# A change to a kernel

A Trainium2 kernel in raw Bass. Each change is traced through the code before it is run; then its result is given, and at the end why.

## The inputs

From the reference program:

~~~python
D_MODEL = 1024
BATCH = 1
SEQ = 256
DEPTH = 2
EXPAND = 2
D_INNER = EXPAND * D_MODEL
N_MEM = 256
EPS = 1e-6
NEG = -1e30
BIG = 1e30
POOL_WINDOWS = (2, 4, 8, 16)
POOL_WIDTH = 3 * D_INNER // 8
POOL_GROUP = POOL_WIDTH // len(POOL_WINDOWS)
RET_HEADS = 4
RET_DK = 128
RET_DV = 192
RET_CHUNK = 128
ROPE_BASE = 10000.0
MEM_HEADS = 4
MEM_DH = 128
MEM_WIDTH = MEM_HEADS * MEM_DH
NSA_HEADS = 12
NSA_KV = 2
NSA_HPG = NSA_HEADS // NSA_KV
NSA_DH = 128
CMP_BLOCK = 32
CMP_STRIDE = 16
CMP_HIDDEN = 256
SLC_BLOCK = 64
SLC_TOPK = 8
WINDOW = 512
NSA_QBLOCK = 32
REL_BUCKETS = 32
REL_MAX_DIST = 128
EVEN_SPLITS = (POOL_WIDTH, RET_HEADS * RET_DK, RET_HEADS * RET_DK, RET_HEADS * RET_DV, MEM_WIDTH, D_INNER)
ODD_SPLITS = (NSA_HEADS * NSA_DH,) + (NSA_KV * NSA_DH,) * 6 + (3 * NSA_HEADS, MEM_WIDTH, D_INNER)
EVEN_COLS = sum(EVEN_SPLITS)
ODD_COLS = sum(ODD_SPLITS)
GRID_W = 64
NA_HEADS = 8
NA_HEAD_DIM = 64
NA_WIN_ROWS = 8
NA_WIN_COLS = 16
MLA_HEADS = 8
MLA_Q_RANK = 384
def setup_inputs(seed=0):
    out = dict(first_inputs(seed))
    for name, value in second_inputs(seed + 1).items():
        if name != "x":
            out[name + "_2"] = value
    return out
def setup_inputs(seed=0):
    import zlib
    import numpy as np
    out = dict(_drawn_inputs(seed))
    spreads = {}
    factors = {'mem_norm_g': 8.0,
     'od_cmp_pe': 3.039,
     'od_cmp_b1': 8.0,
     'norm_mix_2': 7.392,
     'na_rpb_2': 6.171,
     'mla_q_norm_2': 8.0,
     'mla_kv_norm_2': 8.0,
     'norm_moe_2': 3.784,
     'norm_ple_2': 178.154,
     'norm_final_2': 181.211}
    for name, (base, spread) in spreads.items():
        noise = np.random.default_rng([zlib.crc32(name.encode()), seed]).standard_normal(out[name].shape)
        drawn = base * np.exp(spread * noise) if base else spread * noise
        out[name] = __import__('jax').numpy.asarray(drawn.astype(out[name].dtype))
    for name, factor in factors.items():
        out[name] = (out[name] * factor).astype(out[name].dtype)
    return out
~~~

## The kernel

This version passes the check below. Parts that the changes do not touch are left out, as marked.

~~~python
from contextlib import ExitStack
import numpy as np
import concourse.bass as bass
from concourse import mybir
ALU = mybir.AluOpType
ACT = mybir.ActivationFunctionType
F32 = mybir.dt.float32
AX = mybir.AxisListType.X
P = 128
T = 256
TT = T // P
D = 1024
KC = D // P
EPS = 1e-6
NEG = -1e30
RING = 12
SLOT = 2048
RH, RDK, RDV = 4, 128, 192
HALFV = RDV // 2
MH = 4
NH, NKV, HPG = 12, 2, 6
CB, CS, NCMP = 32, 16, 15
BUCKETS = 32
WIN = (2, 4, 8, 16)
PAD = 16
CPAD = 32
BIASW = 384
LAYERS = 2
NAH, NAD = 8, 64
NADR, NADC = 15, 31
GRIDW = 64
MLH, MLN, MLR, MLV = 8, 64, 32, 64
QR, KVR = 384, 256
NE, CAP = 16, 32
NBIAS = 5 * NADC + GRIDW
GC_MEM, GC_EVEN, GC_ODD, GC_POOL, GC_B1, GC_L = 0, 8, 16, 24, 32, 36
GL = 29
# ... lines 38 to 40 left out
    cols = [np.eye(P, dtype=np.float32)]
    at = {"ident": (0, P)}
    def put(name, a):
        a = np.asarray(a, np.float32).reshape(P, -1)
        at[name] = (sum(c.shape[1] for c in cols), a.shape[1])
        cols.append(a)
    tok = np.arange(T).reshape(TT, P).T
# ... lines 48 to 56 left out
    first = np.arange(PAD)
# ... lines 58 to 82 left out
    def __init__(self, eng, sem):
        self.eng, self.sem, self.base, self.n, self.saved = eng, sem, 0, 0, []
    def link(self, ins):
        self.n += 1
        ins.then_inc(self.sem, 1)
        self.eng.wait_ge(self.sem, self.base + self.n)
    def enter(self, i, stride):
        self.saved.append((self.base, self.n, stride))
        self.base, self.n = self.base + self.n + i * stride, 0
    def leave(self, trips):
        base, n, stride = self.saved.pop()
        assert self.n == stride, ("steps of a loop's body", self.n, stride)
        self.base, self.n = base, n + trips * stride
class Ring:
    def __init__(self):
        self.n, self.extra, self.saved = 0, 0, []
    def next(self):
        n = self.n
        self.n += 1
        return n % RING, n // RING + 1 + self.extra, n
# ... lines 103 to 107 left out
        start, extra, units = self.saved.pop()
# ... lines 109 to 112 left out
    take = lambda: [fill.pop(0)] if fill else []
# ... lines 114 to 121 left out
EVEN = ([("norm", 0), ("normT", 0), ("norm", 1), ("uT", 0)] + proj("e_mk", 0) + [("normT", 1)]
        + proj("e_mk", 1) + proj("e_mv", 0) + [("bias", 0), ("uT", 1)] + proj("e_xq", 0, 1) + proj("e_mv", 1)
        + attention(MH, proj("e_gate", 8, 9) + proj("e_rq", 0, 1) + proj("e_rk", 0))
        + proj("e_rk", 1) + proj("e_rv", 0) + [("qkT", i) for i in range(4)] + proj("e_rv", 1, 2)
        + proj("e_za", 0)
        + [("RS", 0)] + proj("e_gate", 4) + [("RS", 1), ("RO", 0)] + proj("e_gate", 5)
# ... lines 128 to 131 left out
ODD = ([("norm", 2)] + proj("o_mk", 0, 1) + [("normT", 2)] + proj("o_mv", 0) + [("uT", 2)] + proj("o_xq", 0, 1) + proj("o_mv", 1)
       + attention(MH, proj("o_gate", 6, 7) + proj("o_kc", 0) + proj("o_vc", 0) + proj("o_ks", 0))
       + proj("o_kw", 0) + [("cmp", 0)] + proj("o_vs", 0) + [("cmpT", 0)] + proj("o_vw", 0) + proj("o_gl", 0)
       + proj("o_q", 0) + [("cmpO", 0)]
       + [("NS", 0)] + proj("o_q", 1)
       + [e for h, f in enumerate([("o_gate", 0), ("o_q", 2), ("o_gate", 1), ("o_q", 3), ("o_gate", 2), ("o_q", 4),
# ... lines 138 to 144 left out
LAYER = (proj("naq", 0, 1) + proj("nak", 0, 1) + proj("nav", 0, 1)
         + [(e[0], e[1]) if e[0] != "proj" else e for e in _NA[:-1]] + [("latent", 0)] + proj("gb", 0) + _NA[-1:]
         + [("LN", 0)] + proj("wq", 0, 1, 2, 3) + proj("wkv", 0, 1, 2, 3, 4, 5) + [("QT", i) for i in range(4)]
         + [(e[0], e[1] + NAH) if e[0] != "proj" else e for e in _ML]
         + [("pT", 0)] + proj("yb", 0, 1, 2, 3) + [("out", 2)])
PLE_W = proj("pw", 0, 1, 2, 3)
PLE_G = proj("pg", 0, 1, 2, 3)
FIRST_TASKS = [e[1:] for e in EVEN + ODD if e[0] == "proj"]
LAYER_TASKS = [e[1:] for e in LAYER + PLE_W + PLE_G if e[0] == "proj"]
PBANKS = 3
# ... lines 155 to 160 left out
    before = len(range(b, len(FIRST_TASKS), PBANKS))
    per = len(range(b, len(LAYER_TASKS), PBANKS))
    return k, b, before + k // PBANKS + 1 + l * per
OUT_ROWS = {0: [(1536 + 256 * i, P) for i in range(2)] + [(768 + 192 * i, HALFV) for i in range(4)]
            + [(192 * i, HALFV) for i in range(4)],
# ... lines 166 to 172 stand in the diff
        n = SHARE.get(name, 1)
# ... lines 174 to 181 left out
FIRST_UNITS = [u for e in EVEN + ODD for u in units_of(e)]
# ... lines 183 to 197 stand in the diff
        rpb_rows = nc.dram_tensor("rpb_rows", [LAYERS, P, NAH, NBIAS], F32, kind="Internal").ap()
        top = [0]
        def take(words):
            top[0] += words
            assert top[0] <= WORDS, top[0]
            return top[0] - words
        def view(off, rows, *dims, start=0):
            n = int(np.prod(dims))
            v = big[start:start + rows, off:off + n]
            if len(dims) == 1:
                return v
            names = "abcd"[:len(dims)]
            return v.rearrange(f"p ({' '.join(names)}) -> p {' '.join(names)}",
                               **{c: d for c, d in zip(names, dims)})
        def strided(off, rows, *dims):
            return bass.AP(big, off, [[WORDS, rows]] + [list(d) for d in dims])
# ... lines 214 to 220 stand in the diff
            o, n = at[name]
# ... lines 222 to 225 left out
        gl = view(take(GL), P, GL)
# ... lines 227 to 234 left out
        G_at = take(20 * T)
        G = view(G_at, P, 20, T)
        memx = view(G_at, P, TT, D)
        memT_at = take(KC * T)
        memT = view(memT_at, P, KC, T)
# ... lines 240 to 245 left out
        xq_at = take(3072)
        e_xq, e_mk, e_mv = (view(xq_at + 1024 * i, P, *d) for i, d in enumerate([(4, T), (4, T), (TT, 512)]))
        pooled = view(xq_at, HALFV, 8, T)
        rr_at = take(2048)
        rr = view(rr_at, P, 2, TT, 512)
# ... lines 251 to 258 stand in the diff
        gnr = view(gst + 32, P, 2, TT)
        rot = view(u_at, P, 2, TT, 4, 64)
        top[0] = arena
# ... lines 262 to 268 stand in the diff
        sx_at = take(3072)
        S_W = 528
        kvc = view(sx_at, P, 2, NKV, T)
        X_at = sx_at + 2 * NKV * T
        Xc = view(X_at, P, 2, CB, CPAD)
# ... lines 274 to 283 stand in the diff
        top[0] = memT_at
        na_at = take(3072)
        naq, nak, nav = (view(na_at + 1024 * i, P, *d) for i, d in enumerate([(4, T), (4, T), (TT, 512)]))
# ... lines 287 to 290 left out
        F_at = take(NAH * NBIAS)
# ... lines 292 to 304 stand in the diff
        prep = view(na_at + 512, P, TT, 4, CAP)
# ... lines 306 to 313 left out
        pT = view(B_at + 1536, P, TT, T)
# ... lines 315 to 319 left out
        consts_in, mem_in, x_in, rows_in, table_in = (sem(n) for n in ("consts_in", "mem_in", "x_in", "rows_in", "table_in"))
        decay_in, biasrow_out, biasT_in, finalg_in, lastg_in = (
# ... lines 322 to 327 stand in the diff
        norm_ss, norm_rstd, u_ready = sem("norm_ss"), sem("norm_rstd"), sem("u_ready")
        uT_psum, uT_ready = sem("uT_psum"), sem("uT_ready")
        proj_done = sem("proj_done")
        evict = [sem(f"evicted{b}") for b in range(PBANKS)]
        tanh_ready = sem("tanh_ready")
        sc_done, negmax, exp_done, recip_done = sem("scores_done"), sem("negmax"), sem("exp_done"), sem("recip_done")
        probs_ready, pT_psum, pT_ready, pv_done, pv_read = (
            sem(n) for n in ("probs_ready", "pT_psum", "pT_ready", "pv_done", "pv_read"))
# ... lines 336 to 340 left out
        pooled_ready = sem("pooled")
# ... lines 342 to 370 left out
        def wait_evicted(eng, l, name, i):
            _, b, n = task_at(l, name, i)
            eng.wait_ge(evict[b], n)
        def bank_of(l, name, i):
# ... lines 375 to 380 stand in the diff
            return j if l is None else 4 + j + 3 * l
        def normT_at(l, j):
            return j if l is None else 3 + j + 3 * l
# ... lines 384 to 398 left out
        G_OF = {"e_gate": lambda i: (HALFV, 2 * i) if i < 8 else (P, 16 + 2 * (i - 8)),
# ... lines 400 to 403 left out
        def _(sp):
# ... lines 405 to 409 left out
            o_off = dict(o_q=0, o_kc=1536, o_vc=1792, o_ks=2048, o_vs=2304, o_kw=2560, o_vw=2816, o_gl=3072,
                         o_xq=3108, o_gate=3620)
            l_off = dict(naq=0, nak=512, nav=1024, ql=1536, kvl=1920, kr=2176, ga=2208, gb=3232)
            def slot_view(s, rows, *dims):
# ... lines 414 to 426 stand in the diff
                name, i = unit[0], unit[1]
# ... lines 428 to 450 left out
                if unit == ("o_kc", 0):
                    wait_done(sp, None, "o_mv", 1)
                    g = a["final_g"]
                    sp.dma_start(finalg, bass.AP(g.tensor, 0, [[0, P], [1, D]])).then_inc(finalg_in, 16)
            def flat(m, *lead):
# ... lines 456 to 480 stand in the diff
                        tall_l(a["w_out_2"], l, D, 0, D, OUT_ROWS[2][unit[2]][0], 256)
                with sp.Fori(0, NE) as e:
# ... lines 483 to 487 left out
                    for half in range(2):
                        for fb in range(2):
                            src = flat(a["moe_w2_2"])[bass.ds(le * D, D), half * 512:(half + 1) * 512]
# ... lines 491 to 497 stand in the diff
            sp.dma_start(lastg, bass.AP(g.tensor, 0, [[0, P], [1, D]])).then_inc(lastg_in, 16)
# ... lines 499 to 502 left out
        def _(pe):
# ... lines 504 to 519 stand in the diff
            def tr(dst, src):
                rows = src.shape[0]
                return nc.tensor.transpose(dst, src, ident[0:rows, 0:rows])
            def norm_T(l, j):
                pe.wait_ge(u_ready, 2 * (normT_at(l, j) + 1))
                for b in range(4):
# ... lines 526 to 529 left out
# ... lines 530 to 574 stand in the diff
                        ins = U.mark(mm(bank[:, 0:384], lnq[:, kk, (i % 2) * P:(i % 2 + 1) * P], wv[:, kk, :],
# ... lines 576 to 590 left out
                elif name in ("ya", "yb"):
                    src = naT if name == "ya" else mlT
                    if name == "ya" and i == 0:
# ... lines 594 to 606 stand in the diff
# ... lines 607 to 659 left out
            def out_proj(l, j):
# ... lines 661 to 675 left out
# ... lines 676 to 681 stand in the diff
# ... lines 682 to 694 left out
            for j, plan in enumerate((EVEN, ODD)):
                kind = "eo"[j]
                P_, _ = (e_P, e_pT) if j == 0 else (o_P, o_pT)
# ... lines 698 to 974 left out
        def _(act):
# ... lines 976 to 994 left out
            def norm_in(l, j, src):
                wait_norm_src(act, l, j)
# ... lines 997 to 1002 stand in the diff
                    for k in (2 * b, 2 * b + 1):
                        A(dst[:, k, :], banks[4 + b][:, (k % 2) * T:(k % 2 + 1) * T], ACT.Copy,
                          scale=gains[:, k:k + 1]).then_inc(uT_ready, 1)
            def copy(dst, src, s):
                return A(dst, src, ACT.Copy).then_inc(s, 1)
            COPY = {
# ... lines 1009 to 1024 left out
            TANH = {"o_gl": lambda i, b: (gts, b[:, :, 0:3 * NH]),
                    "ga": lambda i, b: (G[:, 2 * i:2 * i + 2, :], b),
                    "gb": lambda i, b: (G[:, 8 + 2 * i:10 + 2 * i, :], b)}
            def evacuate(l, name, i):
                bank = bank_of(l, name, i)
                b = bank[:, :].rearrange("p (t c) -> p t c", t=2)
                if name in G_OF:
                    gi = GATES.index((name, i))
                    r = G_OF[name](i)[0]
                    wait_done(act, l, name, i)
                    if gi >= 2:
                        wait_evicted(act, l, *GATES[gi - 2])
                    A(th[0:r, gi % 2], b[0:r], ACT.Tanh, scale=0.5).then_inc(tanh_ready, 1)
                elif name in COPY:
                    wait_done(act, l, name, i)
                    if name == "e_za":
                        act.wait_ge(rows_clear, 3)
                        if i:
                            act.wait_ge(pooled_ready, i)
                    dst, src = COPY[name](i, b)
                    inc_evicted(A(dst, src, ACT.Copy), l, name, i)
                elif name in TANH:
                    wait_done(act, l, name, i)
                    dst, src = TANH[name](i, b)
                    inc_evicted(A(dst, src, ACT.Tanh, scale=0.5), l, name, i)
                elif name == "wq":
                    wait_done(act, l, name, i)
                    dst = Q[:, i % 2, 4 * (i // 2):4 * (i // 2) + 4, :]
                    inc_evicted(A(dst, bank[:, 0:384].rearrange("p (h c) -> p h c", h=4), ACT.Copy), l, name, i)
                elif name == "wkv":
                    wait_done(act, l, name, i)
                    if i % 3 < 2:
                        h0 = 4 * (i // 3) + 2 * (i % 3)
                        ins = A(KT[0:MLN, h0:h0 + 2, :], b[0:MLN], ACT.Copy)
                    else:
                        ins = A(mlv[:, :, 256 * (i // 3):256 * (i // 3) + 256], b, ACT.Copy)
                    inc_evicted(ins, l, name, i)
                elif name == "pg":
                    wait_done(act, l, name, i)
                    if i >= 2:
                        act.wait_ge(x_ple, TT + 4 * l + i - 1)
                    inc_evicted(A(th[:, i % 2], b, ACT.Tanh, scale=0.5), l, name, i)
# ... lines 1067 to 1074 left out
            def copy_pT(h, i, dst):
                act.wait_ge(pT_psum, i + 1)
                if not isinstance(i, int) or i >= 2:
# ... lines 1078 to 1084 stand in the diff
                    if what == "proj":
                        evacuate(None, *entry[1:])
                    elif what == "norm":
                        norm_in(None, h, NORM[h][0])
                        if h == 2:
                            act.wait_ge(biastile_out, 16)
                            act.dma_start(view(biasT_at, P, NH, BIASW), bias_tiles).then_inc(biasT_in, 16)
# ... lines 1092 to 1098 stand in the diff
                        rpb = a["na_rpb_2"]
# ... lines 1100 to 1142 left out
                    elif what == "NT":
# ... lines 1144 to 1150 left out
                        copy(view(pa + 768, NCMP, 256), banks[6][0:NCMP, 256:512], n_pT)
# ... lines 1152 to 1157 stand in the diff
                act.dma_start(rw, a["w_router_2"].rearrange("l d e -> (l d) e")[bass.ds(l * D, D), :]
# ... lines 1159 to 1169 stand in the diff
                    elif what == "T":
# ... lines 1171 to 1185 left out
                with act.Fori(0, NE) as e:
# ... lines 1187 to 1190 left out
                    A(mth, banks[5][:, 0:256], ACT.Tanh, scale=0.5).then_inc(th_ready, 1)
                    act.wait_ge(hT_psum, m + 1)
# ... lines 1193 to 1202 stand in the diff
        def _(dve):
# ... lines 1204 to 1210 left out
            def norm_rows(l, j, src):
                norm_stats(l, j, src)
                V.tensor_scalar(u[:, 1, :], src[:, 1, :], rstd[:, 1:2], None, ALU.mult).then_inc(u_ready, 1)
            def norm_cols(l, j, dst, gains):
                for b in (0, 1):
                    dve.wait_ge(uT_psum, 4 * normT_at(l, j) + b + 1)
                    V.tensor_tensor(dst[:, 2 * b:2 * b + 2, :], banks[4 + b][:, :].rearrange("p (k c) -> p k c", k=2),
                                    gains[:, 2 * b:2 * b + 2].unsqueeze(2).broadcast_to([P, 2, T]),
                                    ALU.mult).then_inc(uT_ready, 1)
                dve.wait_ge(uT_ready, 6 * (normT_at(l, j) + 1))
# ... lines 1221 to 1226 stand in the diff
                    V.scalar_tensor_tensor(out=x[:, t, :], in0=x[:, t, :], scalar=rstd[:, t:t + 1], in1=g,
# ... lines 1228 to 1237 left out
            def evacuate(l, name, i):
                evacuate_task(l, name, i)
                if name in G_OF or name in ("e_rq", "e_rk", "pool", "ya"):
                    wait_evicted(dve, l, name, i)
# ... lines 1242 to 1315 left out
            def add_out(l, j):
                for c in range(4):
                    dve.wait_ge(wout_done, 4 * out_at(l, j) + c + 1)
                    xs = x[:, c // 2, (c % 2) * 512:(c % 2 + 1) * 512]
# ... lines 1320 to 1326 stand in the diff
                        evacuate(None, *entry[1:])
                    elif what == "norm":
                        norm_rows(None, h, NORM[h][0])
                        if h == 0:
                            dve.wait_ge(setup_psum, 1)
                            V.tensor_copy(gT, banks[3][:, 0:GROWS]).then_inc(setup_sb, 1)
# ... lines 1333 to 1339 stand in the diff
                        dve.wait_ge(setup_sb, 3)
# ... lines 1341 to 1343 left out
                    elif what == "V":
                        dve.wait_ge(pv_done, h + MH * j + 1)
                        wait_evicted(dve, None, *(("e_gate", 8 + h // 2) if j == 0 else ("o_gate", 6 + h // 2)))
# ... lines 1347 to 1441 left out
            norm_last(None, 3, finalg, x_ple)
# ... lines 1443 to 1454 stand in the diff
                        dve.wait_ge(pT_psum, i - 1)
# ... lines 1456 to 1536 left out
                with dve.Fori(0, NE) as e:
# ... lines 1538 to 1553 left out
                    for half in range(2):
                        for t in range(TT):
                            dve.wait_ge(scattered, 4 * m + 2 * half + t + 1)
                            xs = x[:, t, half * 512:(half + 1) * 512]
# ... lines 1558 to 1566 stand in the diff
        @block.gpsimd
        def _(pool):
            g = nc.gpsimd
# ... lines 1570 to 1576 stand in the diff
                pool.wait_ge(norm_ss, 2 * (norm_at(l, j) + 1))
                if l is not None:
                    stand(pool)
                steps.link(g.tensor_scalar(ms, ss, 1.0 / D, EPS, ALU.mult, ALU.add))
                g.tensor_tensor(rstd, ms, neghalf[:, 0:2], ALU.pow).then_inc(norm_rstd, 1)
# ... lines 1582 to 1585 left out
            for j, plan in enumerate((EVEN, ODD)):
                for entry in plan:
# ... lines 1588 to 1596 left out
# ... lines 1597 to 1602 stand in the diff
                            steps.link(g.tensor_tensor(d_[:, :, PAD:], s_[:, :, PAD:], s_[:, :, PAD - w_:PAD - w_ + T],
# ... lines 1604 to 1621 left out
            with pool.Fori(0, LAYERS) as l:
# ... lines 1623 to 1651 left out
# ... lines 1652 to 1658 stand in the diff
# ... lines 1659 to 1664 left out
    consts, at, decay, hot = const_arrays()
# ... lines 1666 to 1673 left out
~~~

## The check

Each version is built for the chip and then run in the instruction-level simulator with its race detector on. The run must end, and the outputs must be finite and agree with the reference within bounds. A version can fail by a data race, a semaphore race, a deadlock, NaN or inf, wrong values, a read of memory that it has not written, or a refusal by the build. The simulator fills memory that was never written with NaN and refuses most reads of bytes that still belong to an earlier tile. The race detector takes semaphore waits and drains, with what follows from them, as order. Queue order serves between TensorE's matmuls and transposes, except in the row-tile case below; on another engine it does not order a compute instruction's write after an earlier compute instruction's read, whatever the distance. It also counts as data races, when nothing orders them, two engines on one PSUM bank and 32-partition quadrant, reads included; two matmuls from different row tiles of one tiling mode into one bank and quadrant; and two Pool instructions in which different Q7 cores both read or both write the same 16 partitions, the cores being counted from each operand's start partition. A wait on an engine's compute instruction covers its earlier compute instructions. Most reads of SBUF or PSUM bytes last written under another tensor's name are refused, padding included.

## Change 1, to the kernel above

~~~diff
--- before.py
+++ after.py
@@ -166,7 +166,9 @@
             1: [(128 * c, P) for c in (12, 14, 0, 2, 4, 6, 8, 10)],
             2: [(256 * i, P) for i in range(4)]}
 OUT_CHUNKS = {0: [16, 18, 8, 10, 12, 14, 0, 2, 4, 6], 1: [12, 14, 0, 2, 4, 6, 8, 10], 2: [0, 2, 4, 6]}
-SHARE = {"pool": 4, "wq": 2, "wkv": 3, "ya": 2, "yb": 2, "pw": 2}
+SHARE = {"pool": 4, "wq": 2, "wkv": 3, "ya": 2, "yb": 2}
+SPLIT = {"e_xq", "e_gate", "e_rq", "e_rk", "e_rv", "e_za", "o_xq", "o_gate", "o_q", "o_kc", "o_vc", "o_ks", "o_vs",
+         "o_kw", "o_vw", "o_gl", "naq", "nak", "nav", "ql", "kvl", "kr", "ga", "gb", "pg"}
 def units_of(entry):
     if entry[0] == "proj":
         name, i = entry[1:]
@@ -183,15 +185,61 @@
 LAYER_UNITS = [u for e in LAYER + PLE_W for u in units_of(e)]
 MOE_UNITS = 12
 PLE_UNITS = [u for e in PLE_G for u in units_of(e)]
-PER_LAYER = len(LAYER_UNITS) + NE * MOE_UNITS + len(PLE_UNITS)
+def slots_of(units, start=0):
+    at = {}
+    for u in units:
+        at[u] = start
+        start += 1 + (u[0] in SPLIT)
+    return at, start
+FIRST_AT, FIRST_SLOTS = slots_of(FIRST_UNITS)
+LAYER_AT, _n = slots_of(LAYER_UNITS)
+PLE_AT, PER_LAYER = slots_of(PLE_UNITS, _n + NE * MOE_UNITS)
+LAYER_AT.update(PLE_AT)
+SPLIT_FIRST = [u for u in FIRST_UNITS if u[0] in SPLIT]
+SPLIT_LAYER = [u for u in LAYER_UNITS + PLE_UNITS if u[0] in SPLIT]
+AHEAD = 2
+def with_splits(plan, at):
+    projs = [k for k, e in enumerate(plan) if e[0] == "proj"]
+    put = {}
+    for n, k in enumerate(projs):
+        name, i = plan[k][1:]
+        if name in SPLIT:
+            high = at[(name, i)] + 1
+            where = k
+            for m in range(n - 1, max(n - 1 - AHEAD, -1), -1):
+                u, v = plan[projs[m]][1:]
+                if m == 0:
+                    break
+                u, v = plan[projs[m - 1]][1:]
+                if high - at[(u, v // SHARE.get(u, 1))] > RING - 1:
+                    break
+                where = projs[m]
+            if n < AHEAD and at is not FIRST_AT:
+                where = 0
+            put.setdefault(where, []).append(("split", name, i))
+    out = []
+    for k, e in enumerate(plan):
+        out += put.get(k, []) + [e]
+    return out
+_FIRST = with_splits(EVEN + ODD, FIRST_AT)
+_cut = _FIRST.index(("out", 0)) + 1
+EVEN_PLAN, ODD_PLAN = _FIRST[:_cut], _FIRST[_cut:]
+LAYER_PLAN = with_splits(LAYER, LAYER_AT)
+PLE_PLAN = with_splits(PLE_G, PLE_AT)
+LAYER_HEAD = next(n for n, e in enumerate(LAYER_PLAN) if e[0] != "split")
+PLE_HEAD = next(n for n, e in enumerate(PLE_PLAN) if e[0] != "split")
 def build(nc, a, out, at):
     ctx = ExitStack()
     with ctx:
         def sem(name):
             return ctx.enter_context(nc.semaphore(name))
+        start = (nc.sbuf_base + 31) // 32 * 32
         ring = ctx.enter_context(nc.sbuf_tensor("ring", [P, RING * SLOT], F32))
         WORDS = 28500
         big = ctx.enter_context(nc.sbuf_tensor("big", [P, WORDS], F32))
+        R32 = mybir.dt.float32r
+        ring_r = nc.alloc_sbuf_tensor_at("ring_r", [P, RING * SLOT], R32, offset=start)
+        big_r = nc.alloc_sbuf_tensor_at("big_r", [P, WORDS], R32, offset=start + 4 * RING * SLOT)
         banks = [ctx.enter_context(nc.psum_tensor(f"bank{i}", [P, 512], F32)) for i in range(8)]
         scratch = nc.dram_tensor("bias_rows", [NH, 512], F32, kind="Internal").ap()
         bias_tiles = nc.dram_tensor("bias_tiles", [P, NH, BIASW], F32, kind="Internal").ap()
@@ -214,7 +262,11 @@
         x = view(take(TT * D), P, TT, D)
         u_at = take(TT * D)
         u = view(u_at, P, TT, D)
+        uT_at = top[0]
         uT = view(take(KC * T), P, KC, T)
+        take(KC * T)
+        uT_r, uTh_r = (big_r[:, v_at:v_at + KC * T].rearrange("p (k t) -> p k t", k=KC)
+                       for v_at in (uT_at, uT_at + KC * T))
         ncon = sum(n for _, n in at.values())
         con_at = take(ncon)
         def con(name):
@@ -251,8 +303,8 @@
         att = view(rr_at, P, 2, TT, T)
         on = view(rr_at + 1024, P, 2, TT, RDV)
         rv = view(take(TT * RH * RDV), P, TT, RH * RDV)
-        z_at = take(3 * 2 * (PAD + T))
-        zb = [view(z_at + i * 2 * (PAD + T), HALFV, 2, PAD + T) for i in range(3)]
+        z_at = take(2 * 2 * (PAD + T))
+        zb = [view(z, HALFV, 2, PAD + T) for z in (z_at, xq_at + 2048, z_at + 2 * (PAD + T))]
         decay = view(take(RH * T), P, RH, T)
         gst = take(2 * TT * 6 + 2 * TT * 2 + 8)
         gn6, gn2 = view(gst, P, 2, TT, 6), view(gst + 24, P, 2, TT, 2)
@@ -262,7 +314,7 @@
         qT_at = take(NH * T)
         qT = view(qT_at, P, NH, T)
         o_xq, o_mk, o_mv = (view(qT_at + 1024 * i, P, *d) for i, d in enumerate([(4, T), (4, T), (TT, 512)]))
-        ksw = view(take(2 * NKV * T), P, 2, NKV, T)
+        ksw = view(memT_at + D, P, 2, NKV, T)
         vsw_at = G_at + 16 * T
         vsw = view(vsw_at, P, 2, TT, NKV * P)
         biasT_at = take(NH * BIASW)
@@ -274,10 +326,10 @@
         hs = view(qT_at + 10 * T, P, 2, T)
         o_P, o_pT = view(X_at, P, 2, TT, T), view(u_at, P, 2, TT, T)
         npT = [u_at + 1024 * i for i in range(2)]
-        cz_at = take(4 * 64)
+        cz_at = sx_at + 4 * S_W
         cz, ct = view(cz_at, P, 4, 32), view(cz_at + 128, P, 4, 32)
-        kcmp = view(take(32), P, 32)
-        vcmp = view(take(256), NCMP, NKV, P)
+        kcmp = view(cz_at + 256, P, 32)
+        vcmp = view(cz_at + 288, NCMP, NKV, P)
         gts = view(take(TT * 3 * NH), P, TT, 3 * NH)
         nst = take(4 * 2 * 6)
         nnm, nsum, nrs, nfac = (view(nst + 12 * i, P, 2, TT, 3) for i in range(4))
@@ -292,13 +344,13 @@
         Fb = view(F_at, P, NAH, NBIAS)
         Q = view(F_at, P, TT, MLH, MLN + MLR)
         ql, kvl = view(take(TT * QR), P, TT, QR), view(take(TT * KVR), P, TT, KVR)
-        lnq, lnkv = view(take(3 * T), P, 3, T), view(take(2 * T), P, 2, T)
-        mlv = view(take(1024), P, TT, 512)
+        lnq, lnkv = view(take(3 * T), P, 3, T), view(G_at + 18 * T, P, 2, T)
+        mlv = view(na_at + 1024, P, TT, 512)
         naT = view(take(1024), P, 4, T)
         krr, krb = view(take(64), P, TT, MLR), view(take(64), P, TT, MLR)
         rp_at = take(4 * 128)
         rw = view(take(128), P, KC, NE)
-        ptile = view(take(512), P, TT, T)
+        ptile = view(G_at + 16 * T, P, TT, T)
         b_S, b_pT = view(u_at, P, 2, TT, T), view(u_at + 1024, P, 2, TT, T)
         xg = view(na_at, P, KC, CAP)
         comb = view(na_at + 256, P, T)
@@ -322,6 +374,8 @@
             sem(n) for n in ("decay_in", "biasrow_out", "biasT_in", "finalg_in", "lastg_in"))
         rpb_out, biastile_out = sem("rpb_out"), sem("biastile_out")
         side_in = sem("side_in")
+        lo_ready = sem("weights_low")
+        uTh_ready = sem("uT_high")
         units_in = [sem(f"unit_in{s}") for s in range(RING)]
         begun = sem("weights_begun")
         rows_clear, setup_psum, setup_sb = sem("rows_clear"), sem("setup_psum"), sem("setup_sb")
@@ -375,6 +429,23 @@
             return banks[task_at(l, name, i)[1]]
         def inc_evicted(ins, l, name, i):
             return ins.then_inc(evict[task_at(l, name, i)[1]], 1)
+        def slot_at(l, unit, second=False):
+            if l is None:
+                n = FIRST_AT[unit] + second
+                return n % RING, n // RING + 1, n - RING + 2 if n >= RING else None
+            n = FIRST_SLOTS + LAYER_AT[unit] + second
+            return n % RING, n // RING + 1 + l * (PER_LAYER // RING), n - RING + 2 + l * PER_LAYER
+        def split_at(l, unit):
+            return SPLIT_FIRST.index(unit) if l is None else \
+                len(SPLIT_FIRST) + SPLIT_LAYER.index(unit) + l * len(SPLIT_LAYER)
+        def words_of(name):
+            return KC * {"e_za": 2 * HALFV, "o_gl": 3 * NH, "ql": 192, "kr": MLR}.get(name, 256)
+        def width_of(name, i):
+            return KC * 2 * HALFV if name == "e_gate" and i < 8 else words_of(name)
+        def slot_words(s, n, words=ring):
+            return words[:, s * SLOT:s * SLOT + n]
+        def split_norm(l, j):
+            return j - 1 if l is None else 2 + j // 2 + 2 * l
         def att_at(l, h):
             return h if l is None else 2 * MH + h + l * (NAH + MLH)
         def norm_at(l, j):
@@ -414,13 +485,15 @@
                 v = ring[0:rows, s * SLOT:s * SLOT + int(np.prod(dims))]
                 return v.rearrange("p (a b) -> p a b", a=dims[0]) if len(dims) == 2 else \
                     v.rearrange("p (a b c) -> p a b c", a=dims[0], b=dims[1])
-            def load(src, rows, *dims):
+            def load(src, rows, *dims, split=False):
                 s, rnd, n = w.next()
                 if n >= RING:
                     sp.wait_ge(begun, n - RING + 2 + (rnd - n // RING - 1) * RING)
                 sp.dma_start(slot_view(s, rows, *dims), src).then_inc(units_in[s], 16)
+                if split:
+                    w.next()
             def tall(m, c0, n):
-                load(m[:, c0:c0 + n].rearrange("(k p) c -> p k c", p=P), P, KC, n)
+                load(m[:, c0:c0 + n].rearrange("(k p) c -> p k c", p=P), P, KC, n, split=name in SPLIT)
             def wide(m, r0, rows):
                 load(m[r0:r0 + 2 * rows, :].rearrange("(k p) c -> p k c", p=rows), rows, 2, D)
             for unit in FIRST_UNITS:
@@ -456,25 +529,26 @@
                 return m.rearrange("l e d f -> (l e d) f") if len(m.shape) == 4 else m.rearrange("l d f -> (l d) f")
             def rows_of(m, l, n, r0, rows, c0, cols):
                 return flat(m)[bass.ds(l * n + r0, rows), c0:c0 + cols]
-            def tall_l(m, l, n, c0, cols, r0=0, rows=None):
+            def tall_l(m, l, n, c0, cols, r0=0, rows=None, split=False):
                 rows = rows or n
-                load(rows_of(m, l, n, r0, rows, c0, cols).rearrange("(k p) c -> p k c", p=P), P, rows // P, cols)
+                load(rows_of(m, l, n, r0, rows, c0, cols).rearrange("(k p) c -> p k c", p=P), P, rows // P, cols,
+                     split=split)
             with sp.Fori(0, LAYERS) as l:
                 w.enter(l, PER_LAYER)
                 for unit in LAYER_UNITS:
                     name, i = unit[0], unit[1]
                     if name == "ql":
-                        tall_l(a["w_in_2"], l, D, l_off[name] + 192 * i, 192)
+                        tall_l(a["w_in_2"], l, D, l_off[name] + 192 * i, 192, split=True)
                     elif name == "kr":
-                        tall_l(a["w_in_2"], l, D, l_off[name], MLR)
+                        tall_l(a["w_in_2"], l, D, l_off[name], MLR, split=True)
                     elif name in l_off:
-                        tall_l(a["w_in_2"], l, D, l_off[name] + 256 * i, 256)
+                        tall_l(a["w_in_2"], l, D, l_off[name] + 256 * i, 256, split=True)
                     elif name == "wq":
                         tall_l(a["mla_wq_up_2"], l, QR, 384 * i, 384)
                     elif name == "wkv":
                         tall_l(a["mla_wkv_up_2"], l, KVR, 512 * i, 512)
                     elif name == "pw":
-                        tall_l(a["ple_w_2"], l, 256, 512 * i, 512)
+                        tall_l(a["ple_w_2"], l, 256, 256 * i, 256)
                     elif name in ("ya", "yb"):
                         tall_l(a["w_na_o_2"] if name == "ya" else a["w_mla_o_2"], l, 512, 512 * i, 512)
                     else:
@@ -491,7 +565,7 @@
                             load(src.rearrange("(j b p) c -> b p j c", b=2, p=P)[fb], P, 4, 512)
                     w.leave(NE)
                 for name, i in PLE_UNITS:
-                    tall_l(a["ple_gate_w_2"], l, D, 256 * i, 256)
+                    tall_l(a["ple_gate_w_2"], l, D, 256 * i, 256, split=True)
                 w.leave(LAYERS)
             sp.wait_ge(x_ready, 4 * (2 + LAYERS))
             g = a["norm_final_2"]
@@ -504,16 +578,25 @@
             mm = nc.tensor.matmul
             w = Ring()
             class Unit:
-                def __init__(s):
+                before = 1
+                def __init__(s, l=None, split=None):
                     s.slot, rnd, _ = w.next()
-                    pe.wait_ge(units_in[s.slot], 16 * rnd)
-                    s.first = True
+                    if split:
+                        pe.wait_ge(lo_ready, split_at(l, split) + 1)
+                        s.high = w.next()[0]
+                    else:
+                        pe.wait_ge(units_in[s.slot], 16 * rnd)
+                    s.first, s.step = True, Unit.before
+                    Unit.before = 2 if split else 1
                 def at(s, rows, *dims):
                     v = ring[0:rows, s.slot * SLOT:s.slot * SLOT + int(np.prod(dims))]
                     return v.rearrange("p (a b) -> p a b", a=dims[0])
+                def parts(s, n):
+                    return [slot_words(x_, KC * n, ring_r).rearrange("p (a b) -> p a b", a=KC) for x_ in (s.slot, s.high)]
                 def mark(s, ins):
                     if s.first:
-                        ins.then_inc(begun, 1)
+                        if s.step:
+                            ins.then_inc(begun, s.step)
                         s.first = False
                     return ins
             unit = [None]
@@ -530,45 +613,64 @@
                     ins.then_inc(uT_psum, 1)
             def wait_uT(l, j):
                 pe.wait_ge(uT_ready, 6 * (normT_at(l, j) + 1))
-            def feat(bank, wv, width, src, k_n, chunks=2):
+            def product(dst, terms, start, stop):
+                for n, (lhsT, rhs) in enumerate(terms):
+                    ins = unit[0].mark(mm(dst, lhsT, rhs, start=start and n == 0, stop=stop and n == len(terms) - 1))
+                return ins
+            def feat(bank, n, src, k_n, chunks=2, wv=None):
+                width = n // chunks
                 for c in range(chunks):
+                    cols = slice(c * width, (c + 1) * width)
                     for k in range(k_n):
-                        ins = unit[0].mark(mm(bank[0:width, c * T:(c + 1) * T], wv[:, k, c * width:(c + 1) * width],
-                                              src[:, k, :], start=k == 0, stop=k == k_n - 1))
+                        if src is uT:
+                            lo, hi = unit[0].parts(n)
+                            wh, wl, xh, xl = hi[:, k, cols], lo[:, k, cols], uTh_r[:, k, :], uT_r[:, k, :]
+                            terms = [(wh, xh), (wh, xl), (wl, xh)]
+                        else:
+                            terms = [((unit[0].at(P, k_n, n) if wv is None else wv)[:, k, cols], src[:, k, :])]
+                        ins = product(bank[0:width, c * T:(c + 1) * T], terms, k == 0, k == k_n - 1)
                 return ins
-            def tok(bank, wv, n, src, k_n, c0=0):
+            def tok(bank, n, src, k_n):
                 for t in range(TT):
+                    toks = slice(t * P, (t + 1) * P)
                     for k in range(k_n):
-                        ins = unit[0].mark(mm(bank[:, t * T:t * T + n], src[:, k, t * P:(t + 1) * P],
-                                              wv[:, k, c0:c0 + n], start=k == 0, stop=k == k_n - 1))
+                        if src is uT:
+                            lo, hi = unit[0].parts(n)
+                            wh, wl, xh, xl = hi[:, k, :], lo[:, k, :], uTh_r[:, k, toks], uT_r[:, k, toks]
+                            terms = [(xh, wh), (xl, wh), (xh, wl)]
+                        else:
+                            terms = [(src[:, k, toks], unit[0].at(P, k_n, n)[:, k, :])]
+                        ins = product(bank[:, t * T:t * T + n], terms, k == 0, k == k_n - 1)
                 return ins
             def project(l, name, i):
                 k, b, n = task_at(l, name, i)
                 if i % SHARE.get(name, 1) == 0:
-                    unit[0] = Unit()
+                    unit[0] = Unit(l, (name, i) if name in SPLIT else None)
+                    if l is not None and (name, i) == ("naq", 0):
+                        unit[0].step = 2
                 if not isinstance(n, int) or n > 1:
                     pe.wait_ge(evict[b], n - 1)
                 if name in ("o_mk", "o_mv", "pw"):
                     pe.wait_ge(x_ready, 4 * out_at(l, 2 if name == "pw" else 0) + b + 1)
                 bank, U = banks[b], unit[0]
                 if name in ("e_mk", "o_mk"):
-                    ins = feat(bank, U.at(P, KC, 256), P, memT, KC)
+                    ins = feat(bank, 256, memT, KC)
                 elif name in ("e_mv", "o_mv"):
-                    ins = tok(bank, U.at(P, KC, 256), 256, memT, KC)
+                    ins = tok(bank, 256, memT, KC)
                 elif name == "e_za" or (name == "e_gate" and i < 8):
-                    ins = feat(bank, U.at(P, KC, 2 * HALFV), HALFV, uT, KC)
+                    ins = feat(bank, 2 * HALFV, uT, KC)
                 elif name in ("e_rq", "e_rk", "e_rv", "o_vs", "o_vw", "nav", "kvl"):
-                    ins = tok(bank, U.at(P, KC, 256), 256, uT, KC)
+                    ins = tok(bank, 256, uT, KC)
                 elif name == "o_gl":
-                    ins = tok(bank, U.at(P, KC, 3 * NH), 3 * NH, uT, KC)
+                    ins = tok(bank, 3 * NH, uT, KC)
                 elif name == "ql":
-                    ins = tok(bank, U.at(P, KC, 192), 192, uT, KC)
+                    ins = tok(bank, 192, uT, KC)
                 elif name == "kr":
-                    ins = tok(bank, U.at(P, KC, MLR), MLR, uT, KC)
+                    ins = tok(bank, MLR, uT, KC)
                 elif name == "pool":
                     pe.wait_ge(pooled_ready, i + 1)
                     wv = U.at(HALFV, 8, 2 * HALFV)
-                    ins = feat(bank, wv[:, 2 * i:2 * i + 2, :], HALFV, pooled[:, 2 * i:2 * i + 2, :], 2)
+                    ins = feat(bank, 2 * HALFV, pooled[:, 2 * i:2 * i + 2, :], 2, wv=wv[:, 2 * i:2 * i + 2, :])
                 elif name == "wq":
                     wv = U.at(P, 3, 384)
                     for kk in range(3):
@@ -594,13 +696,13 @@
                         pe.wait_ge(pv_read, att_at(l, NAH - 1) + 1)
                     if name == "yb" and i == 0:
                         pe.wait_ge(pv_read, att_at(l, NAH + MLH - 1) + 1)
-                    ins = feat(bank, U.at(P, 4, 512)[:, :, (i % 2) * 256:(i % 2 + 1) * 256], P, src, 4)
+                    ins = feat(bank, 256, src, 4, wv=U.at(P, 4, 512)[:, :, (i % 2) * 256:(i % 2 + 1) * 256])
                 elif name == "pw":
-                    ins = tok(bank, U.at(P, 2, 512), 256, pT, 2, (i % 2) * 256)
+                    ins = tok(bank, 256, pT, 2)
                 elif name == "pg":
-                    ins = tok(bank, U.at(P, KC, 256), 256, uT, KC)
+                    ins = tok(bank, 256, uT, KC)
                 else:
-                    ins = feat(bank, U.at(P, KC, 256), P, uT, KC)
+                    ins = feat(bank, 256, uT, KC)
                 ins.then_inc(proj_done, 1)
             def scores(l, h, i, kind):
                 bank = banks[3 + h % 2]
@@ -676,6 +778,8 @@
                 n = len(OUT_ROWS[j])
                 for i, (_, rows) in enumerate(OUT_ROWS[j]):
                     U = Unit()
+                    if j == 1 and i == n - 1:
+                        U.step = 0
                     if j == 1 and i >= 2:
                         pe.wait_ge(n_y, 2 * (i - 2) + 2)
                     wv = U.at(rows, 2, D)
@@ -997,6 +1101,21 @@
                 A(u[:, 0, :], src[:, 0, :], ACT.Square, accum_out=ss[:, 0:1]).then_inc(norm_ss, 1)
                 act.wait_ge(norm_rstd, norm_at(l, j) + 1)
                 A(u[:, 0, :], src[:, 0, :], ACT.Copy, scale=rstd[:, 0:1]).then_inc(u_ready, 1)
+            def split(l, name, i):
+                unit = (name, i)
+                s0, rnd, _ = slot_at(l, unit)
+                s1, _, free = slot_at(l, unit, True)
+                act.wait_ge(units_in[s0], 16 * rnd)
+                if free is not None:
+                    act.wait_ge(begun, free)
+                n = width_of(name, i)
+                A(slot_words(s1, n, ring_r), slot_words(s0, n), ACT.Copy).then_inc(units_in[s1], 16)
+            def norm_high(l, j, gains):
+                for b in (2, 3):
+                    act.wait_ge(uT_psum, 4 * normT_at(l, j) + b + 1)
+                    for k in (2 * b, 2 * b + 1):
+                        A(uTh_r[:, k, :], banks[4 + b][:, (k % 2) * T:(k % 2 + 1) * T], ACT.Copy,
+                          scale=gains[:, k:k + 1]).then_inc(uTh_ready, 1)
             def norm_out(l, j, dst, gains):
                 for b in (2, 3):
                     act.wait_ge(uT_psum, 4 * normT_at(l, j) + b + 1)
@@ -1078,7 +1197,7 @@
                     act.wait_ge(pv_done, i - 1)
                 copy(dst[:, h % 2].rearrange("p t c -> p (t c)"), banks[5 + h % 2][:, :], pT_ready)
             NORM = {0: (memx, memT, gT[:, GC_MEM:]), 1: (x, uT, gT[:, GC_EVEN:]), 2: (x, uT, gT[:, GC_ODD:])}
-            for j, plan in enumerate((EVEN, ODD)):
+            for j, plan in enumerate((EVEN_PLAN, ODD_PLAN)):
                 P_, pT_ = (e_P, e_pT) if j == 0 else (o_P, o_pT)
                 for entry in plan:
                     what, h = entry[0], entry[1]
@@ -1092,7 +1211,12 @@
                     elif what == "normT":
                         if h == 0:
                             act.wait_ge(setup_sb, 2)
-                        norm_out(None, h, *NORM[h][1:])
+                        if h:
+                            norm_high(None, h, NORM[h][2])
+                        else:
+                            norm_out(None, h, *NORM[h][1:])
+                    elif what == "split":
+                        split(None, *entry[1:])
                     elif what == "bias":
                         act.wait_ge(setup_sb, 3)
                         act.dma_start(scratch, brow).then_inc(biasrow_out, 16)
@@ -1152,6 +1276,8 @@
             wait_norm_src(act, None, 3)
             A(u[:, 0, :], x[:, 0, :], ACT.Square, accum_out=ss[:, 0:1]).then_inc(norm_ss, 1)
             with act.Fori(0, LAYERS) as l:
+                for entry in LAYER_PLAN[:LAYER_HEAD]:
+                    split(l, *entry[1:])
                 norm_in(l, 0, x)
                 act.wait_ge(rpb_out, 16 * 2 * LAYERS)
                 act.dma_start(Fb, rpb_rows.rearrange("l p h n -> (l p) h n")[bass.ds(l * P, P)]).then_inc(side_in, 16)
@@ -1159,11 +1285,13 @@
                               .rearrange("(k p) e -> p k e", p=P)).then_inc(side_in, 16)
                 act.dma_start(ptile, a["p_2"].rearrange("l o t c -> (l o t) c")[bass.ds(l * T, T), :]
                               .rearrange("(k p) c -> p k c", p=P)).then_inc(side_in, 16)
-                norm_out(l, 0, uT, gl)
-                for entry in LAYER:
+                norm_high(l, 0, gl)
+                for entry in LAYER_PLAN[LAYER_HEAD:]:
                     what, h = entry[0], entry[1]
                     if what == "proj":
                         evacuate(l, *entry[1:])
+                    elif what == "split":
+                        split(l, *entry[1:])
                     elif what == "S":
                         na = h < NAH
                         exps(h, att_at(l, h), b_S, 1.0 if na else (MLN + MLR) ** -0.5, not na)
@@ -1193,10 +1321,15 @@
                     copy(hT, banks[7][:, 0:256], hT_ready)
                     act.wait_ge(down_done, 2 * m + 1)
                     copy(ob[:, 0:512], banks[5][:, :], ob_ready)
+                for entry in PLE_PLAN[:PLE_HEAD]:
+                    split(l, *entry[1:])
                 norm_in(l, 2, x)
-                norm_out(l, 2, uT, gl[:, 16:])
-                for entry in PLE_G:
-                    evacuate(l, *entry[1:])
+                norm_high(l, 2, gl[:, 16:])
+                for entry in PLE_PLAN[PLE_HEAD:]:
+                    if entry[0] == "split":
+                        split(l, *entry[1:])
+                    else:
+                        evacuate(l, *entry[1:])
             wait_norm_src(act, LAYERS, 0)
             A(u[:, 0, :], x[:, 0, :], ACT.Square, accum_out=ss[:, 0:1]).then_inc(norm_ss, 1)
         @block.vector
@@ -1221,6 +1354,30 @@
             def norm(l, j, src, dst, gains):
                 norm_rows(l, j, src)
                 norm_cols(l, j, dst, gains)
+            def norm_parts(l, j, gains):
+                base = 4 * normT_at(l, j)
+                for b in (0, 1):
+                    dve.wait_ge(uT_psum, base + b + 1)
+                    steps.link(V.tensor_tensor(uTh_r[:, 2 * b:2 * b + 2, :],
+                                               banks[4 + b][:, :].rearrange("p (k c) -> p k c", k=2),
+                                               gains[:, 2 * b:2 * b + 2].unsqueeze(2).broadcast_to([P, 2, T]), ALU.mult))
+                for k in range(KC):
+                    if k >= 4:
+                        dve.wait_ge(uTh_ready, 4 * split_norm(l, j) + k - 3)
+                    ins = V.scalar_tensor_tensor(
+                        out=uT_r[:, k, :], in0=banks[4 + k // 2][:, (k % 2) * T:(k % 2 + 1) * T],
+                        scalar=gains[:, k:k + 1], in1=uTh_r[:, k, :].bitcast(F32), op0=ALU.mult, op1=ALU.subtract)
+                    if k >= 2:
+                        ins.then_inc(uT_ready, 1)
+                dve.wait_ge(uT_ready, 6 * (normT_at(l, j) + 1))
+            def split(l, name, i):
+                unit = (name, i)
+                s0, _, _ = slot_at(l, unit)
+                s1, rnd, _ = slot_at(l, unit, True)
+                dve.wait_ge(units_in[s1], 16 * rnd)
+                n = width_of(name, i)
+                V.tensor_tensor(slot_words(s0, n, ring_r), slot_words(s0, n), slot_words(s1, n, ring_r).bitcast(F32),
+                                ALU.subtract).then_inc(lo_ready, 1)
             def norm_last(l, j, g, signal):
                 norm_stats(l, j, x)
                 for t in range(TT):
@@ -1320,7 +1477,7 @@
                     done(dve, V.scalar_tensor_tensor(out=xs, in0=banks[c][:, :], scalar=0.5, in1=xs, op0=ALU.mult,
                                                      op1=ALU.add), x_ready, 4 * out_at(l, j) + c + 1)
             NORM = {0: (memx, memT, gT[:, GC_MEM:]), 1: (x, uT, gT[:, GC_EVEN:]), 2: (x, uT, gT[:, GC_ODD:])}
-            for j, plan in enumerate((EVEN, ODD)):
+            for j, plan in enumerate((EVEN_PLAN, ODD_PLAN)):
                 for entry in plan:
                     what, h = entry[0], entry[1]
                     if what == "proj":
@@ -1333,7 +1490,12 @@
                             V.tensor_copy(view(peT_at, P, 64), banks[3][:, P:P + 64]).then_inc(setup_sb, 1)
                             dve.wait_ge(setup_sb, 2)
                     elif what == "normT":
-                        norm_cols(None, h, *NORM[h][1:])
+                        if h:
+                            norm_parts(None, h, NORM[h][2])
+                        else:
+                            norm_cols(None, h, *NORM[h][1:])
+                    elif what == "split":
+                        split(None, *entry[1:])
                     elif what == "bias":
                         dve.wait_ge(setup_psum, 2)
                         V.tensor_copy(brow, banks[3][0:NH, :]).then_inc(setup_sb, 1)
@@ -1443,12 +1605,17 @@
             with dve.Fori(0, LAYERS) as l:
                 steps.enter(l, STEPS_LAYER)
                 done(dve, V.tensor_copy(gl, gT[:, bass.ds(GC_L + l * GL, GL)]), gl_ready, l + 1)
-                norm(l, 0, x, uT, gl)
-                for entry in LAYER:
+                for entry in LAYER_PLAN[:LAYER_HEAD]:
+                    split(l, *entry[1:])
+                norm_rows(l, 0, x)
+                norm_parts(l, 0, gl)
+                for entry in LAYER_PLAN[LAYER_HEAD:]:
                     what, h = entry[0], entry[1]
                     i = att_at(l, h) if what in "STV" else None
                     if what == "proj":
                         evacuate(l, *entry[1:])
+                    elif what == "split":
+                        split(l, *entry[1:])
                     elif what == "S" and h < NAH:
                         dve.wait_ge(nabias, NAH * l + h + 1)
                         dve.wait_ge(sc_done, i + 1)
@@ -1558,9 +1725,15 @@
                             V.tensor_tensor(xs, banks[2 * t + half][:, :], xs, ALU.add).then_inc(x_acc, 1)
                             dve.wait_ge(x_acc, 4 * m + 2 * half + t + 1)
                     steps.leave(NE)
-                norm(l, 2, x, uT, gl[:, 16:])
-                for entry in PLE_G:
-                    evacuate(l, *entry[1:])
+                for entry in PLE_PLAN[:PLE_HEAD]:
+                    split(l, *entry[1:])
+                norm_rows(l, 2, x)
+                norm_parts(l, 2, gl[:, 16:])
+                for entry in PLE_PLAN[PLE_HEAD:]:
+                    if entry[0] == "split":
+                        split(l, *entry[1:])
+                    else:
+                        evacuate(l, *entry[1:])
                 steps.leave(LAYERS)
             dve.wait_ge(lastg_in, 16)
             norm_last(LAYERS, 0, lastg, y_out)
@@ -1570,7 +1743,7 @@
             steps = Steps(pool, g_step)
             g.memset(grow, 0.0).then_inc(rows_clear, 1)
             g.memset(table, 1.0).then_inc(rows_clear, 1)
-            g.memset(view(z_at, HALFV, 6, PAD + T)[:, :, 0:PAD], 0.0).then_inc(rows_clear, 1)
+            g.memset(view(z_at, HALFV, 4, PAD + T)[:, :, 0:PAD], 0.0).then_inc(rows_clear, 1)
             pool.wait_ge(consts_in, 16)
             neghalf = con("neghalf")
             def norm(l, j):
@@ -1597,6 +1770,8 @@
                     elif entry[1:2] == ("e_za",):
                         i = entry[2]
                         wait_evicted(pool, None, "e_za", i)
+                        if i == 0:
+                            steps.link(g.memset(zb[1][:, :, 0:PAD], 0.0))
                         s_, w_ = zb[0], 1
                         for n in range(i + 1):
                             d_ = zb[1 + n % 2]
@@ -1652,7 +1827,7 @@
                 norm(l, 2)
                 steps.leave(LAYERS)
             norm(LAYERS, 0)
-STEPS_LAYER, POOL_LAYER = 67, 5
+STEPS_LAYER, POOL_LAYER = 71, 5
 _INS = ["x", "mem", "norm_g", "final_g", "mem_norm_g", "rel_bias", "ev_w_in", "ev_pool_w", "ev_pool_scale",
         "ev_w_mem_kv", "ev_w_out", "od_w_in", "od_cmp_pe", "od_cmp_w1", "od_cmp_b1", "od_cmp_w2", "od_w_mem_kv",
         "od_w_out", "p_2", "norm_mix_2", "w_in_2", "na_rpb_2", "mla_q_norm_2", "mla_wq_up_2", "mla_kv_norm_2",
~~~

### Trace

1. The hunks, in order.
- `SHARE` drops `pw`; `SPLIT` names the units that take two ring slots; `with_splits` adds `split` entries.
- `ring_r` and `big_r` are new float32r tensors at `start` and `start + 4 * RING * SLOT`, over `ring` and `big`.
- A second `take(KC * T)`; `uT_r` and `uTh_r` are views of `big_r`.
- `zb`, `ksw`, `cz`, `kcmp`, `vcmp`, `lnkv`, `mlv`, `ptile` move onto bytes of other buffers.
- New semaphores `lo_ready`, `uTh_ready`; index helpers `slot_at`, `split_at`, `split_norm`.
- SP: `load` skips a slot for split units; `pw` becomes four loads of 256 columns.
- PE: `Unit` waits on `lo_ready`, `begun` steps by 0, 1 or 2, three matmuls per `k`.
- ACT: `split`, `norm_high`. DVE: `norm_parts`, `split`.
- Pool: memsets of the pads; `STEPS_LAYER` 67 to 71.

2. Placement of the aliases. `ring` holds 12 × 2048 × 4 = 98304 bytes and `big` 28500 × 4 = 114000 bytes, 212304 in all, unchanged, and the aliases add none. `big_r` starts at `start + 98304`, which is where `big` lies if it follows `ring` directly. Both offsets are multiples of 4, as a 4-byte dtype needs. The extra 2048 words meet `assert top[0] <= WORDS`; the other `take` lines are left out, so the total cannot be formed.

3. Names on the `uT` bytes. Are they read under the name that wrote them? ACT writes `uTh_r[:, k, :]` for k = 4..7, DVE writes `uTh_r[:, 2 * b:2 * b + 2, :]` for k = 0..3 and `out=uT_r[:, k, :]` for all k. Readers are `uTh_r[:, k, :].bitcast(F32)` and the PE terms `xh, xl`, all views of `big_r`. Every `src is uT` path goes to `uT_r` and `uTh_r`. The norm with j = 1 in the layer loop is in lines left out. In the printed lines the names agree.

4. Names on the ring slots. SP writes slot s0 as `ring`. ACT reads `slot_words(s0, n)` as `ring` and writes `slot_words(s1, n, ring_r)`. DVE reads s0 as `ring`, reads s1 as `ring_r`, writes s0 as `ring_r`. PE reads both through `parts`, as `ring_r`, `KC * n` words. For `o_gl` that is 8 × 36 = 288 words and `words_of` gives 288; for `ql` 1536 both; for `kr` 256 both; for `e_gate` i < 8 and `e_za` 1536 both. Widths match.

5. The order inside one split. ACT waits `units_in[s0] >= 16 * rnd` and increments `units_in[s1]` by 16; DVE waits on that before it overwrites s0, so ACT's read of s0 is finished. PE waits `lo_ready >= split_at + 1`. First slots: `e_mk` 0 and 1, `e_mv` 0 take 0, 1, 2; `e_xq` 0 takes 3 and 4; `e_xq` 1 takes 5 and 6; `e_mv` 1 takes 7; `e_gate` 8 takes 8 and 9; `e_gate` 9 takes 10 and 11; `e_rq` 0 takes n = 12 and 13, slots 0 and 1 in round 2. `units_in[4]` has ACT as incrementer in round 1 and may have a DMA later. The Trainium skill, "Trainium Kernel Development and Optimization", lists 16 for DMA semaphores and 1 for compute semaphores; whether a shared one is refused, the Trainium skill does not say. This stays open.

6. `begun` as a release. Each first matmul adds the slot count of the unit before. Values: 1, 2, 3 after slots 0, 1, 2; `e_xq` 0 adds 1, giving 4; `e_xq` 1 adds 2, giving 6. The load of n = 12 waits for 2: unit 1 has begun, so unit 0 is finished, since matmuls complete in program order. ACT's write of n = 13 waits for 3, after unit 1. n = 15 waits for 5 and n = 16 for 6; both are met when `e_xq` 1 begins, after `e_xq` 0. The value jumps from 4 to 6, and only one increment crosses 5. At the loop entry `U.step = 0` and `step = 2` on `naq` 0 keep the sum: the last `out` unit omits 1 and `naq` 0 adds 2. On trip l = 1 the 2 is the last `pg`. A release is only delayed, never early.

7. Step count. `norm_parts` adds two `steps.link` calls and runs twice per layer: 67 + 4 = 71, as the constant says.

8. `uT_ready` and `uTh_ready`. DVE increments for k = 2..7, six per norm, matching `6 * (normT_at + 1)`. `split_norm` gives 0, 1 for the first part and 2, 3, 4, 5 for (l, j) = (0,0), (0,2), (1,0), (1,2). ACT adds four per call in that sequence. The counts agree.

9. PSUM banks in the split norm, first met at `("normT", 1)`. Before, DVE read banks 4 and 5 and ACT banks 6 and 7. Now `norm_parts` reads `banks[4 + k // 2]` for all k. With `split_norm` = 0: k = 4 waits `uTh_ready >= 1` and reads bank 6, columns 0:256; k = 5 waits 2; k = 6 waits 3 and reads bank 7; k = 7 waits 4. ACT's `norm_high` issues k = 4 (bank 6, 0:256), k = 5 (bank 6, 256:512), k = 6, k = 7 (bank 7), each adding 1.

10. Is DVE's k = 4 read ordered against ACT's k = 5 read? Value 1 comes from ACT's k = 4 instruction and covers only that and earlier ones. ACT's k = 5 instruction follows with no wait, since `act.wait_ge(uT_psum, ...)` stands outside the inner loop, and it waits on nothing from DVE. Both touch bank 6 on all 128 partitions, so all four quadrants. The other DVE waits before it, on `uT_psum` and its own steps, say nothing of ACT's k = 5. The Trainium skill, "PSUM — Partial Sum Buffer", states that a ScalarE read and a VectorE read on one bank and quadrant collide even at disjoint columns. The check counts this pair, reads included. The same holds for DVE k = 6 (wait 3) against ACT k = 7 on bank 7. No line orders either pair.

11. Moved buffers, briefly. `zb[1]` at `xq_at + 2048` covers `e_mv`; 544 words fit in its 1024, and its pad is cleared at `e_za` 0, after attention in the plan. `cz_at = sx_at + 2112`, and `vcmp` ends at 2112 + 288 + 256 = 2656, inside 3072 but over `Xc` (1024 to 3072); the ordering lines are left out. `ksw`, `mlv`, `ptile`, `lnkv` likewise depend on omitted lines. All of these come later than step 10.

12. Weighing. The build points of steps 2 and 5 cannot be decided from the printed lines. Names, counts and ring releases close. The unordered pair of step 10 follows from the printed waits on every schedule and arrives at the first split norm, before any moved buffer is used. The version is expected to fail there with a PSUM bank conflict between ScalarE and VectorE.

Verdict before the run: it fails with a data race (chance of passing: 7 in 100).

### Result

The version failed with a data race.

~~~text
PsumBankConflict: PSUM bank conflict (core 0): DVE READ(bank6) and the earlier Activation READ(bank6) both use PSUM bank 6, partitions 0-31, and nothing orders them: the earlier instruction is Activation instruction #30 and engine DVE is only synchronized with Activation instructions through #29.
Prior Instruction I-5981 : ACT Activation out=[dt.float32r@big_r_50_set+7424:[[28500, 128], [1, 256]]] in=[dt.float32@bank6_set+256:[[512, 128], [1, 256]], 0, dt.float32@big_set+9110:[[28500, 128], [1, 1]], 0] func=ActivationFunctionType.Copy  update:S[uT_high]++1
Current Instruction I-7110 : DVE TensorScalarPtr wait:S[uT_high]>=1 out=[dt.float32r@big_r_50_set+5120:[[28500, 128], [1, 256]]] in=[dt.float32@bank6_set:[[512, 128], [1, 256]], dt.float32@big_set+9109:[[28500, 128], [1, 1]], dt.float32@big_r_50_set+7168:[[28500, 128], [1, 256]]] op0=AluOpType.mult reverse0=False op1=AluOpType.subtract reverse1=False apply_transpose=False is_tensor_scalar_addr=False is_scalar_tensor_tensor=True is_tensor_tensor_scan=False negate_second_output=False  update:S[uT_ready]++1
~~~

## Trying a fix

Step 10 found it: DVE's k = 4 read of bank 6 waits only for uT_high>=1, while Activation #30 reads columns 256:512 of bank6 and DVE is synchronized through #29. One repair is to count both ACT reads per bank; bank 7 needs a repair too.

~~~diff
--- before.py
+++ after.py
@@ -1364,5 +1364,5 @@
                 for k in range(KC):
                     if k >= 4:
-                        dve.wait_ge(uTh_ready, 4 * split_norm(l, j) + k - 3)
+                        dve.wait_ge(uTh_ready, 4 * split_norm(l, j) + 2 * (k // 2) - 2)
                     ins = V.scalar_tensor_tensor(
                         out=uT_r[:, k, :], in0=banks[4 + k // 2][:, (k % 2) * T:(k % 2 + 1) * T],
~~~

For k = 4 and 5 the wait is now base + 2, for k = 6 and 7 base + 4, so ACT has finished both reads of a bank before DVE enters it. ACT waits on nothing from DVE between its four copies, so no deadlock arises, and no increment or step count changes. The risk lies behind this fault: moved buffers, ring slots shared by DMA and ACT increments, and the loop's releases, whose ordering lines are partly left out. Chance of passing: 70 in 100.

The patched version passed the check.

The run confirms the cure: with the waits at 2 and 4 above the base, the check accepts both banks and the rest of the change; the patched version was not run on a chip. It gives up only the overlap of VectorE's k = 4 and k = 6 reads with ScalarE's k = 5 and k = 7 reads. The repeated waits at k = 5 and k = 7 add no order. Bank 7's half was not tested alone.

## Why change 1 failed

The deciding rule is in the check and in the Trainium skill, "PSUM — Partial Sum Buffer": two engines on one bank and quadrant collide, read against read and at disjoint columns too. In the passing kernel `norm_cols` kept VectorE on banks 4 and 5 and `norm_out` kept ScalarE on banks 6 and 7. On a chip the overlap, where it occurs, raises `PSUM_COLLISION` and mostly gives readers wrong data, by that page's measurements; not run here.

The trace in hindsight. Step 10 decided it; step 9 supplied the wait values. One remark in step 12 is false: the pair does not come before any moved buffer is used, since Pool's memset at its start, over `view(z_at, HALFV, 4, PAD + T)`, already clears the pad of `zb[2]`, which the change moves to `z_at + 2 * (PAD + T)`. The verdict does not rest on it. The second pair that step 10 named, on bank 7, was not reported, and the patched version closes it with the wait for 4. The patched version differs from the failing one only in the wait line, so the check accepts the space total of step 2, the increment by 16 from ScalarE on `units_in` in step 5, and the moved buffers of step 11. Steps 2, 3 and 11 rested partly on left-out lines, and the slot numbers of steps 5 and 6 on `proj`, `attention` and `units_of`, which are not printed in full.

To carry over. When two engines use the same PSUM bank and quadrant, reads included, check that each access of one is ordered before or after each access of the other. A wait that covers only the piece whose data is needed can leave the other engine's next access to that bank and quadrant unordered.
